# Moving two of the four weight sums of each mixed up-projection block from GpSimd to VectorE, with a new semaphore and renumbered sum counts

A Trainium2 kernel in raw Bass, reviewed for correctness before it was run.

## The reference

~~~python
import math
import jax, jax.numpy as jnp
from jax import lax
import numpy as np
D_MODEL = 1024
BATCH = 1
SEQ = 512
DEPTH = 2
MEM_LEN = 256
N_MIXERS = 2
N_A = (DEPTH + N_MIXERS - 1) // N_MIXERS
N_B = DEPTH // N_MIXERS
ROPE_THETA = 10000.0
NORM_EPS = 1e-6
DA_HEADS = D_MODEL // 128
DA_QK_DIM = 64
DA_V_DIM = 2 * DA_QK_DIM
DA_Q_BLOCK = 128
DB_PAIRS = ((128, 1), (512, 4), (2048, 16))
DB_SLOTS = 8
DB_HEAD_DIM = 128
DB_Q_BLOCK = 64
XA_HEADS = 4
XA_HEAD_DIM = D_MODEL // XA_HEADS
D_FF = 4 * D_MODEL
kernel_name = 'hybrid_diff_dilated_encoder'
def rms_norm(x, g):
    xf = x.astype(jnp.float32)
    y = xf * lax.rsqrt(jnp.mean(xf * xf, axis=-1, keepdims=True) + NORM_EPS)
    return (y * g.astype(jnp.float32)).astype(x.dtype)
def rope(t, positions):
    dh = t.shape[-1]
    inv = ROPE_THETA ** (-jnp.arange(0, dh, 2, dtype=jnp.float32) / dh)
    ang = positions.astype(jnp.float32)[..., None] * inv
    ang = ang.reshape(ang.shape[:2] + (1,) * (t.ndim - 3) + (dh // 2,))
    cos, sin = jnp.cos(ang), jnp.sin(ang)
    tf = t.astype(jnp.float32)
    t1, t2 = tf[..., : dh // 2], tf[..., dh // 2:]
    return jnp.concatenate([t1 * cos - t2 * sin, t1 * sin + t2 * cos], axis=-1).astype(t.dtype)
def diff_attention(h, positions, w_qkv, lam, subln_g, w_o, lambda_init):
    B, S, _ = h.shape
    H, dq, dv = DA_HEADS, DA_QK_DIM, DA_V_DIM
    qkv = h @ w_qkv
    q, k, v = jnp.split(qkv, [H * 2 * dq, 2 * H * 2 * dq], axis=-1)
    q = rope(q.reshape(B, S, H, 2, dq), positions)
    k = rope(k.reshape(B, S, H, 2, dq), positions)
    v = v.reshape(B, S, H, dv)
    lamf = lam.astype(jnp.float32)
    lam_full = jnp.exp(jnp.sum(lamf[0] * lamf[1])) - jnp.exp(jnp.sum(lamf[2] * lamf[3])) + lambda_init
    nblk = S // DA_Q_BLOCK
    qb = q.reshape(B, nblk, DA_Q_BLOCK, H, 2, dq).transpose(1, 0, 2, 3, 4, 5)
    scale = dq ** -0.5
    def block(qi):
        s = jnp.einsum('bqhcd,bkhcd->bhcqk', qi, k).astype(jnp.float32) * scale
        p = jax.nn.softmax(s, axis=-1)
        a = (p[:, :, 0] - lam_full * p[:, :, 1]).astype(v.dtype)
        return jnp.einsum('bhqk,bkhd->bqhd', a, v)
    o = lax.map(block, qb)
    o = o.transpose(1, 0, 2, 3, 4).reshape(B, S, H, dv)
    o = rms_norm(o, subln_g) * (1.0 - lambda_init)
    return o.reshape(B, S, H * dv) @ w_o
def banded_attention(q, k, v, radius):
    N, L, H, Dh = q.shape
    QB = DB_Q_BLOCK
    nb = -(-L // QB)
    Lp = nb * QB
    KB = QB + 2 * radius
    q = jnp.pad(q, ((0, 0), (0, Lp - L), (0, 0), (0, 0)))
    kpad = ((0, 0), (radius, Lp - L + radius), (0, 0), (0, 0))
    k = jnp.pad(k, kpad)
    v = jnp.pad(v, kpad)
    idx = (jnp.arange(nb) * QB)[:, None] + jnp.arange(KB)[None, :]
    kb = k[:, idx]
    vb = v[:, idx]
    qb = q.reshape(N, nb, QB, H, Dh)
    rel = jnp.arange(KB)[None, :] - radius - jnp.arange(QB)[:, None]
    key_pos = idx - radius
    mask = (jnp.abs(rel) <= radius)[None] & ((key_pos >= 0) & (key_pos < L))[:, None, :]
    s = jnp.einsum('nbqhd,nbkhd->nbhqk', qb, kb).astype(jnp.float32) * (Dh ** -0.5)
    s = jnp.where(mask[None, :, None], s, -jnp.inf)
    m = jnp.max(s, axis=-1, keepdims=True)
    p = jnp.exp(s - m)
    den = jnp.sum(p, axis=-1, keepdims=True)
    o = jnp.einsum('nbhqk,nbkhd->nbqhd', (p / den).astype(v.dtype), vb)
    lse = (m + jnp.log(den))[..., 0]
    o = o.reshape(N, Lp, H, Dh)[:, :L]
    lse = lse.transpose(0, 1, 3, 2).reshape(N, Lp, H)[:, :L]
    return o, lse
def dilated_group(q, k, v, dilation, radius):
    B, S, H, Dh = q.shape
    L = S // dilation
    def split(t):
        return t.reshape(B, L, dilation, H, Dh).transpose(0, 2, 1, 3, 4).reshape(B * dilation, L, H, Dh)
    o, lse = banded_attention(split(q), split(k), split(v), radius)
    o = o.reshape(B, dilation, L, H, Dh).transpose(0, 2, 1, 3, 4).reshape(B, S, H, Dh)
    lse = lse.reshape(B, dilation, L, H).transpose(0, 2, 1, 3).reshape(B, S, H)
    return o, lse
def dilated_attention(h, positions, w_qkv, w_o):
    B, S, _ = h.shape
    G, H, Dh = len(DB_PAIRS), DB_SLOTS, DB_HEAD_DIM
    qkv = (h @ w_qkv).reshape(B, S, 3, G, H, Dh)
    q = rope(qkv[:, :, 0], positions)
    k = rope(qkv[:, :, 1], positions)
    v = qkv[:, :, 2]
    outs, lses = [], []
    for g, (window, dil) in enumerate(DB_PAIRS):
        o, lse = dilated_group(q[:, :, g], k[:, :, g], v[:, :, g], dil, (window // 2) // dil)
        outs.append(o)
        lses.append(lse)
    wts = jax.nn.softmax(jnp.stack(lses), axis=0)
    o = jnp.einsum('gbsh,gbshd->bshd', wts, jnp.stack(outs).astype(jnp.float32)).astype(h.dtype)
    return o.reshape(B, S, H * Dh) @ w_o
def memory_cross_attention(h, mem, mem_g, wq, wkv, wo):
    B, S, _ = h.shape
    H, Dh = XA_HEADS, XA_HEAD_DIM
    M = mem.shape[1]
    mn = rms_norm(mem, mem_g)
    q = (h @ wq).reshape(B, S, H, Dh)
    kv = (mn @ wkv).reshape(B, M, 2, H, Dh)
    s = jnp.einsum('bqhd,bkhd->bhqk', q, kv[:, :, 0]).astype(jnp.float32) * (Dh ** -0.5)
    p = jax.nn.softmax(s, axis=-1).astype(h.dtype)
    o = jnp.einsum('bhqk,bkhd->bqhd', p, kv[:, :, 1])
    return o.reshape(B, S, H * Dh) @ wo
def squared_relu_mlp(h, w_up, w_down):
    return jnp.square(jax.nn.relu(h @ w_up)) @ w_down
def setup_inputs(seed: int = 0) -> dict:
    key = jax.random.key(seed)
    ks = jax.random.split(key, 24)
    def gain(k, shape):
        return 1.0 + 0.05 * jax.random.normal(k, shape, jnp.float32)
    def weight(k, shape, fan_in):
        return jax.random.normal(k, shape, jnp.float32) * (fan_in ** -0.5)
    D = D_MODEL
    da_w = DA_HEADS * DA_V_DIM
    db_w = len(DB_PAIRS) * DB_SLOTS * DB_HEAD_DIM
    xa_w = XA_HEADS * XA_HEAD_DIM
    x = jax.random.normal(ks[0], (BATCH, SEQ, D), jnp.float32)
    mem = jax.random.normal(ks[1], (BATCH, MEM_LEN, D), jnp.float32)
    positions = (jnp.arange(SEQ, dtype=jnp.int32)[None, :]
                 + jax.random.randint(ks[2], (BATCH, 1), 0, 1024, dtype=jnp.int32))
    return {
        'x': x,
        'mem': mem,
        'positions': positions,
        'mix_pre_g': gain(ks[3], (DEPTH, D)),
        'mix_post_g': gain(ks[4], (DEPTH, D)),
        'da_w_qkv': weight(ks[5], (N_A, D, 3 * da_w), D),
        'da_lambda': 0.1 * jax.random.normal(ks[6], (N_A, 4, DA_QK_DIM), jnp.float32),
        'da_subln_g': gain(ks[7], (N_A, DA_V_DIM)),
        'da_w_o': weight(ks[8], (N_A, da_w, D), da_w),
        'db_w_qkv': weight(ks[9], (N_B, D, 3 * db_w), D),
        'db_w_o': weight(ks[10], (N_B, DB_SLOTS * DB_HEAD_DIM, D), DB_SLOTS * DB_HEAD_DIM),
        'xa_pre_g': gain(ks[11], (DEPTH, D)),
        'mem_g': gain(ks[12], (DEPTH, D)),
        'xa_wq': weight(ks[13], (DEPTH, D, xa_w), D),
        'xa_wkv': weight(ks[14], (DEPTH, D, 2 * xa_w), D),
        'xa_wo': weight(ks[15], (DEPTH, xa_w, D), xa_w),
        'xa_post_g': gain(ks[16], (DEPTH, D)),
        'ffn_pre_g': gain(ks[17], (DEPTH, D)),
        'w_up': weight(ks[18], (DEPTH, D, D_FF), D),
        'w_down': weight(ks[19], (DEPTH, D_FF, D), D_FF),
        'ffn_post_g': gain(ks[20], (DEPTH, D)),
    }
def reference(x, mem, positions, mix_pre_g, mix_post_g, da_w_qkv, da_lambda, da_subln_g, da_w_o,
              db_w_qkv, db_w_o, xa_pre_g, mem_g, xa_wq, xa_wkv, xa_wo, xa_post_g,
              ffn_pre_g, w_up, w_down, ffn_post_g):
    for i in range(DEPTH):
        j = i // N_MIXERS
        h = rms_norm(x, mix_pre_g[i])
        if i % N_MIXERS == 0:
            lambda_init = 0.8 - 0.6 * math.exp(-0.3 * i)
            mix = diff_attention(h, positions, da_w_qkv[j], da_lambda[j], da_subln_g[j], da_w_o[j], lambda_init)
        else:
            mix = dilated_attention(h, positions, db_w_qkv[j], db_w_o[j])
        x = x + rms_norm(mix, mix_post_g[i])
        h = rms_norm(x, xa_pre_g[i])
        x = x + rms_norm(memory_cross_attention(h, mem, mem_g[i], xa_wq[i], xa_wkv[i], xa_wo[i]), xa_post_g[i])
        h = rms_norm(x, ffn_pre_g[i])
        x = x + rms_norm(squared_relu_mlp(h, w_up[i], w_down[i]), ffn_post_g[i])
    return x
_drawn_inputs = setup_inputs
def setup_inputs(seed=0):
    import zlib
    import numpy as np
    out = dict(_drawn_inputs(seed))
    spreads = {}
    factors = {}
    for name, (base, spread) in spreads.items():
        noise = np.random.default_rng([zlib.crc32(name.encode()), seed]).standard_normal(out[name].shape)
        drawn = base * np.exp(spread * noise) if base else spread * noise
        out[name] = __import__('jax').numpy.asarray(drawn.astype(out[name].dtype))
    for name, factor in factors.items():
        out[name] = (out[name] * factor).astype(out[name].dtype)
    return out
~~~

## The kernel before

This version passed the check below.

Parts that the change does not touch are left out, as marked.

~~~python
import math
from contextlib import ExitStack
import numpy as np
import concourse.bass as bass
from concourse import mybir
D = 1024
S = 512
MEM = 256
P = 128
KT = D // P
NB = 512
EPS = 1e-6
THETA = 10000.0
DA_HEADS, DA_DQ = 8, 64
LAMBDA_INIT = 0.8 - 0.6 * math.exp(-0.3 * 0)
GROUPS, DB_DH = 3, 128
HALF = 4
DIL = 4
RADIUS = 64
XA_HEADS, XA_DH = 4, 256
XB = XA_DH // P
FF = 4 * D
CHUNKS = FF // D
MASKED = -1.0e37
LAYER_GAINS = ["mix_pre_g", "mix_post_g", "xa_pre_g", "mem_g", "xa_post_g", "ffn_pre_g", "ffn_post_g"]
# ... lines 26 to 48 left out
UNITS, TOTAL_UNITS = numbered(
    ["qkv0", "o0", "kv0", "xq0", "xo0", "ff0", "qkv1a", "qkv1b", "o1", "kv1", "xq1", "xo1", "ff1"],
    [6, 2, 4, 2, 2, 2 * CHUNKS + 2, 3 * GROUPS, 3 * GROUPS, 2, 4, 2, 2, 2 * CHUNKS + 2])
SPLIT_NAMES = ["pre0", "o0", "mem0", "xpre0", "xo0", "fpre0", "ff0", "pre1", "o1", "mem1", "xpre1", "xo1",
               "fpre1", "ff1"]
SPLITS, _ = numbered(SPLIT_NAMES, [KT * CHUNKS if n.startswith("ff") else KT for n in SPLIT_NAMES])
STAGED_NAMES = [n for n in SPLIT_NAMES if n[:2] in ("me", "ff")]
STAGED, _ = numbered(STAGED_NAMES, [KT * CHUNKS if n.startswith("ff") else KT for n in STAGED_NAMES])
STAT_NAMES = ["pre0", "mem0", "mix0", "xpre0", "xa0", "fpre0", "ff0",
              "pre1", "mix1", "xpre1", "xa1", "fpre1", "ff1"]
STATS, _ = numbered(STAT_NAMES, [1] * len(STAT_NAMES))
STAT_BEFORE = {"pre0": UNITS["qkv0"] + 1, "mem0": UNITS["o0"], "ff0": UNITS["qkv1a"], "pre1": UNITS["qkv1a"] + 1, "ff1": TOTAL_UNITS}
for _l in "01":
    STAT_BEFORE.update({"mix" + _l: UNITS["kv" + _l], "xpre" + _l: UNITS["xq" + _l] + 1,
                        "xa" + _l: UNITS["ff" + _l], "fpre" + _l: UNITS["ff" + _l] + 1})
PLAN = [(None, None), (None, None), (0, None), (1, None), (None, 0), (2, None), (None, 1), (3, None), (None, 2),
        (4, None), (None, 3), (5, None), (None, 4), (6, None), (None, 5), (7, None),
        (None, 6), (None, 7), (None, 8)]
FIRST_PLANNED = PLAN.index((0, None))
X_LOADS = [(0, 1), (1, 2)] + [(k, k + 2) for k in range(2, KT, 2)]
FIRST_PAIRS = {0: (0,), 2: (1,), 3: (2,), 4: (3,)}
BOUNDARIES = {"xa0": 0, "ff0": 1, "xa1": 2, "ff1": 3}
HALVED = (0, 1, 2)
HALVES = (slice(0, S // 2), slice(S // 2, S))
FRONT, BACK = HALVES
COLUMN_TILE = 32
WARM_MATMULS = 12
FRONT_PAIRS = {1: 1, 3: 2, 6: 3}
LATE_TILES = range(KT // 2, KT)
PRODUCTS = 7
QUARTER = P * HALF
MIXED_UNITS = 2 * (CHUNKS - 1)
P_A11, P_T2, P_T1, P_T3, P_A21, P_T4, P_A22 = range(PRODUCTS)
BANK_OF = (0, 1, 2, 3, 0, 3, 2)
SUMS, FIRSTS, JOINS = 4, 2, 4
SUM_OF = {P_T2: 2, P_T1: 1, P_T3: 4, P_A22: 3}
FOLDED = 7
NEVER = 9
UPPER, LOWER = slice(0, HALF), slice(HALF, KT)
INPUT_QUARTERS = ((UPPER, FRONT), (LOWER, FRONT), (LOWER, BACK))
SUM_QUARTERS = ((UPPER, FRONT), (UPPER, BACK), (LOWER, BACK), (LOWER, FRONT))
A11, A21, A22 = range(3)
LINE_PAD = 176
LATE_RESTS = ((), (2, 3), (4, 5), ())
REGION = 9 * KT * 256
T1, T3, T2, T4 = range(4)
SUMMED_BY_DVE = {"xpre0": 7, "fpre0": 6, "pre1": 6, "xpre1": 7, "fpre1": 6}
POOLED = {n: SUMMED_BY_DVE.get(n, 4 if n[:2] in ("xa", "ff") else 1 if n == "pre0" else KT) for n in STAT_NAMES}
def summed(name, k=None):
    before = sum(POOLED[n] - 1 for n in STAT_NAMES[:STATS[name]] if (n in SUMMED_BY_DVE) == (name in SUMMED_BY_DVE))
    return before + (POOLED[name] - 1 if k is None else k)
def stat_bank(name):
    return 4 * (STAT_BEFORE[name] % 2) + 3
def banks_out(u, m, ii=0, nb=4):
    return ii * 4 + (4 * (u // 2) + (m + 1) * (4 // nb))
def by_residue(ap):
    return ap.rearrange("p (r l) -> p r l", r=DIL)
def tile_of(ap, t):
    if t < DIL - 1:
        return by_residue(ap)[:, :, 16 + 32 * t:48 + 32 * t]
    return ap.rearrange("p (r c i) -> p r c i", r=DIL, i=16)[:, :, 0::7, :]
def residue(ap, r):
    return ap.rearrange("p (l r) -> p r l", r=DIL)[:, r]
def build(nc, x, mem, positions, gains, consts, lam, subln_g, da_w_qkv, da_w_o, db_w_qkv, db_w_o,
          xa_wq, xa_wkv, xa_wo, w_up, w_down, out):
    f32, f32r, bf16, i32 = mybir.dt.float32, mybir.dt.float32r, mybir.dt.bfloat16, mybir.dt.int32
    ACT = mybir.ActivationFunctionType
    ALU = mybir.AluOpType
    AX = mybir.AxisListType
    def tiles(w):
        return w.rearrange("(r a p) (n c) -> r n p a c", a=2, p=P, c=NB)
    with ExitStack() as ctx:
        def sb(name, shape, dt=f32, scope=ctx):
            return scope.enter_context(nc.sbuf_tensor(name, shape, dt))
        def sem(name):
            return ctx.enter_context(nc.semaphore(name))
# ... lines 125 to 193 left out
        ps = ctx.enter_context(nc.psum_tensor("ps", [P, 8, NB], f32))
        spare = sq[:, :, :].rearrange("p k s -> p (k s)")
        half_row = half[:, :, :].rearrange("p n s -> p (n s)")
        sums_at = ((spare, 0), (spare, QUARTER), (spare, 2 * QUARTER)), ((half_row, 0), (half_row, QUARTER), (spare, 3328))
        def mixed_temp(b, n):
            row, at = sums_at[b % 2][n]
            return row[:, at:at + QUARTER].rearrange("p (t c) -> p t c", t=HALF)
# ... lines 201 to 203 left out
        stage_row = stage[:, :, :].rearrange("p n s -> p (n s)")
        def quarters(j):
            return raw[:, j].rearrange("p a c -> p (a c)").rearrange("p (t c) -> p t c", t=HALF)
        def slot(weights, i):
            flat = weights[:, :, :, :].rearrange("p j a c -> p (j a c)")
            return flat[:, i * QUARTER:(i + 1) * QUARTER].rearrange("p (t c) -> p t c", t=HALF)
        def mixed_source(b, i):
            upper, lower = quarters(2 * (b % 2)), quarters(2 * (b % 2) + 1)
            s2, s1, s4 = [mixed_temp(b, n) for n in range(3)]
            return (upper[:, :, 0:P], s2, s1, upper[:, :, P:2 * P], lower[:, :, 0:P], lower[:, :, P:2 * P], s4)[i]
        def of_block(b, per, at, ii=0):
            return ii * (4 * per) + (per * b + at)
        def first_tile(b):
# ... lines 217 to 223 left out
        bank_out = [sem("bank_out0"), sem("bank_out1")]
        hi_ready = sem("hi_ready")
        lo_ready = sem("lo_ready")
        staged = sem("staged")
        sq_ready = sem("sq_ready")
        sq_summed = sem("sq_summed")
        stat_done = sem("stat_done")
        ln_done = sem("ln_done")
        rstd_ready = sem("rstd_ready")
        y_scaled = sem("y_scaled")
        x_ready = sem("x_ready")
        sq_summed_dve = sem("sq_summed_dve")
        y_cleared = sem("y_cleared")
        front_done = sem("front_done")
        share_front = sem("share_front")
        sq_front = sem("sq_front")
        sq_parts = sem("sq_parts")
        sq_gathered = sem("sq_gathered")
        stat_front = sem("stat_front")
        ln_front = sem("ln_front")
        rstd_front = sem("rstd_front")
        y_front = sem("y_front")
        x_front = sem("x_front")
        hi_front = sem("hi_front")
        lo_front = sem("lo_front")
        mixed_loaded = [sem(f"mixed_loaded{j}") for j in range(4)]
        mixed_sum = sem("mixed_sum")
        mixed_hi = sem("mixed_hi")
        mixed_lo = sem("mixed_lo")
        product_done = sem("product_done")
        first_read = sem("first_read")
        product_joined = sem("product_joined")
        hidden_relu = sem("hidden_relu")
        folded_base = sem("folded_base")
        folded_hi = sem("folded_hi")
        folded_sum = sem("folded_sum")
        folded_lo = sem("folded_lo")
        rope_done = sem("rope_done")
        sub_sq = sem("sub_sq")
        sub_stat = sem("sub_stat")
        sub_ln = sem("sub_ln")
        sub_rstd = sem("sub_rstd")
        sub_y = sem("sub_y")
        cols_done = sem("cols_done")
        cols_read = sem("cols_read")
        tables_scaled = sem("tables_scaled")
        x_loaded = [sem(f"x_loaded{j}") for j in range(len(X_LOADS))]
        gain_loaded = sem("gain_loaded")
        small_loaded = sem("small_loaded")
        mem_loaded = sem("mem_loaded")
        dve_step = sem("dve_step")
        constants = sem("constants")
        phase_ready = sem("phase_ready")
        mask_step = sem("mask_step")
        angles = sem("angles")
# ... lines 279 to 334 left out
        def _(sp):
            def block_read(b, j, ii):
                sp.wait_ge(mixed_lo, of_block(b, PRODUCTS, (P_T4 if j % 2 else P_T3) + 1, ii))
            def load_mixed(layer, n, ii=0, last_unit=None):
                w = w_up[layer].rearrange("(h t p) (b c) -> h b p t c", t=HALF, p=P, c=2 * P)
                for j in range(4):
# ... lines 341 to 345 left out
                    src = w[bass.ds(j % 2, 1), bass.ds(ii * 4 + (4 * (n // 2 + 1) + 2 * (n % 2) + j // 2), 1)]
                    sp.dma_start(quarters(j), src[0, 0]).then_inc(mixed_loaded[j], 16)
            def load_unit(u, w, row_pair, col, ii=0, pairs=range(4), mixed=None):
                for j in pairs:
# ... lines 350 to 421 left out
        def _(pool):
            sums = 0
            def square_sum(name, k, squares):
                nonlocal sums
                if k == 0:
                    return
                pool.wait_ge(sq_ready, KT * STATS[name] + k + 1)
                pool.wait_ge(sq_summed, sums)
                nc.gpsimd.tensor_tensor(squares[:, 0, :], squares[:, 0, :], squares[:, k, :],
                                        ALU.add).then_inc(sq_summed, 1)
                sums += 1
                assert sums == summed(name, k)
            nc.gpsimd.memset(ones[:, :], 1.0).then_inc(constants, 1)
            nc.gpsimd.memset(eps[:, :], EPS).then_inc(constants, 1)
            nc.gpsimd.memset(ident[:, :], 0.0).then_inc(constants, 1)
            pool.wait_ge(constants, 3)
            nc.gpsimd.affine_select(out=ident[:, :], in_=ident[:, :], compare_op=ALU.not_equal, fill=1.0,
                                    base=0, pattern=[[-1, P]], channel_multiplier=1).then_inc(constants, 1)
            def build_masks():
                steps = 0
                def fits(part, rows, base, slope, pattern, fill=MASKED):
                    nonlocal steps
                    pool.wait_ge(mask_step, steps)
                    nc.gpsimd.affine_select(out=part[rows], in_=part[rows], compare_op=ALU.is_ge, fill=fill,
                                            base=base, pattern=pattern,
                                            channel_multiplier=slope).then_inc(mask_step, 1)
                    steps += 1
                def copied(part, source):
                    nonlocal steps
                    pool.wait_ge(mask_step, steps)
                    nc.gpsimd.tensor_copy(part, source).then_inc(mask_step, 1)
                    steps += 1
                nc.gpsimd.memset(mask[:, :, :], 0.0).then_inc(mask_step, 1)
                steps += 1
                last, dil = DIL - 1, slice(2 * P, 3 * P)
# ... lines 457 to 475 left out
                for t in range(1, last):
                    copied(mask[:, t, 0:2 * P], mask[:, 0, 0:2 * P])
                pool.wait_ge(mask_step, steps)
                nc.gpsimd.tensor_tensor(mask[:, last, dil], mask[:, last, dil], mask[:, last, 3 * P:4 * P],
                                        ALU.add).then_inc(mask_step, 1)
                steps += 1
                pool.wait_ge(phase_ready, 1)
                for t in range(DIL):
                    for a in range(2):
# ... lines 485 to 487 left out
            def rope_sum(value, parity, dst, n):
                pool.wait_ge(bank_out[parity], value)
                nc.gpsimd.tensor_tensor(dst, dst, half[:, n % 2:n % 2 + 1, :], ALU.add).then_inc(rope_done, 1)
            def by_token(dst):
                return [(dst, lambda ap: ap)]
            def by_residue(dst):
                return [(dst.rearrange("p o (r l) -> p o l r", r=DIL),
                         lambda ap: ap.rearrange("p o (l r) -> p o l r", r=DIL))]
            def by_tile(dst):
                split = (DIL - 1) * P
                return [(dst[:, :, 0:split].rearrange("p o (t r j) -> p (o t) j r", r=DIL, j=32),
                         lambda ap: ap[:, :, 64:64 + split].rearrange("p o (t j r) -> p (o t) j r", r=DIL, j=32)),
                        (dst[:, :, split:S].rearrange("p o (r c i) -> p (o c) i r", r=DIL, i=16),
                         lambda ap: ap.rearrange("p o (c i r) -> p (o c) i r", i=16, r=DIL)[:, 0::7])]
            def rope_sum_placed(value, parity, dst, n, placed):
                pool.wait_ge(bank_out[parity], value)
                for part, source in placed(dst):
                    last = nc.gpsimd.tensor_tensor(part, source(stage[:, n % 2:n % 2 + 1, :]),
                                                   source(half[:, n % 2:n % 2 + 1, :]), ALU.add)
                last.then_inc(rope_done, 1)
            def mixed_sums(layer, n, ii=0):
                for s in range(2):
                    b = 2 * (MIXED_UNITS * layer + n) + s
                    upper, lower = quarters(2 * s), quarters(2 * s + 1)
                    w11, w21, w12, w22 = upper[:, :, 0:P], upper[:, :, P:2 * P], lower[:, :, 0:P], lower[:, :, P:2 * P]
                    loads = ii * 32 + 16 * (MIXED_UNITS * layer + n + 1)
                    pool.wait_ge(mixed_loaded[2 * s], loads)
                    pool.wait_ge(mixed_loaded[2 * s + 1], loads)
                    s2_sb, s1_sb, s4_sb = [mixed_temp(b, t) for t in range(3)]
                    if b > 1:
                        pool.wait_ge(mixed_lo, of_block(b - 2, PRODUCTS, P_A22 + 1, ii))
                    nc.gpsimd.tensor_tensor(s1_sb, w21, w22, ALU.add).then_inc(mixed_sum, 1)
                    pool.wait_ge(mixed_sum, of_block(b, SUMS, 1, ii))
                    nc.gpsimd.tensor_tensor(s2_sb, s1_sb, w11, ALU.subtract).then_inc(mixed_sum, 1)
                    pool.wait_ge(mixed_sum, of_block(b, SUMS, 2, ii))
                    nc.gpsimd.tensor_tensor(s4_sb, w12, s2_sb, ALU.subtract).then_inc(mixed_sum, 1)
                    nc.gpsimd.tensor_tensor(w21, w11, w21, ALU.subtract).then_inc(mixed_sum, 1)
            for n in range(16):
                u = UNITS["qkv0"] + n // 4
                dst = (q0 if n < 8 else k0)[:, n % 8:n % 8 + 1, :]
                rope_sum(banks_out(u, n % 4), u % 2, dst, n)
            for layer in range(2):
                if layer == 0:
                    for k in range(KT):
                        square_sum("mem0", k, mem_sq)
                for k in range(POOLED[f"mix{layer}"]):
                    square_sum(f"mix{layer}", k, sq)
                if layer == 0:
                    build_masks()
                for k in range(POOLED[f"xa{layer}"]):
                    square_sum(f"xa{layer}", k, sq)
                wait_added(pool, 3 * layer + 1, KT - 1)
                pool.wait_ge(rstd_ready, STATS[f"fpre{layer}"] + 1)
                nc.gpsimd.memset(y_sb[:, :, :], 0.0).then_inc(y_cleared, 1)
                pool.wait_ge(folded_lo, FOLDED * (layer + 1))
                mixed_sums(layer, 0)
                with pool.Fori(0, CHUNKS - 2) as c:
                    for n in (1, 2):
                        mixed_sums(layer, n, c)
                mixed_sums(layer, MIXED_UNITS - 1)
                for k in range(POOLED[f"ff{layer}"]):
                    square_sum(f"ff{layer}", k, sq)
                if layer == 0:
                    for name in ("qkv1a", "qkv1b"):
                        u = UNITS[name]
                        def rope_sums(kind, g, ii):
                            for m in range(HALF):
                                rope_sum_placed(banks_out(u + kind, m, ii), (u + kind) % 2,
                                                (k1 if kind % 2 else q1)[:, g, m, :], m,
                                                (by_tile, by_token, by_tile, by_residue)[kind])
                        for kind in range(2):
                            rope_sums(kind, slice(0, 1), 0)
                        with pool.Fori(0, GROUPS - 1) as g:
                            for kind in range(2, 4):
                                rope_sums(kind, bass.ds(g + 1, 1), g)
        @block.scalar
        def _(act):
            def heads_of(g, ii=0, mixed=None):
                act.wait_ge(raw_loaded[g % 4], ii * 32 + 16 * (g // 4 + 1))
                if mixed is not None:
                    act.wait_ge(product_done, of_block(mixed, PRODUCTS, min(2 * (g % 4) + 2, PRODUCTS), ii))
                elif g >= 4:
                    v, j = divmod(g - 4, 4)
                    if j < 3:
                        act.wait_ge(pair_used, ii * 6 + (3 * v + j + 1))
                    else:
                        act.wait_ge(bank_done, ii * 8 + 4 * (v + 1))
                nc.scalar.activation(w_hi[:, g % 4], raw[:, g % 4], ACT.Copy).then_inc(w_hi_ready, 1)
            def mixed_head(b, i, ii=0, after_unit=None):
                if i in SUM_OF:
                    act.wait_ge(mixed_sum, of_block(b, SUMS, SUM_OF[i], ii))
                else:
                    act.wait_ge(mixed_loaded[2 * (b % 2) + (i != P_A11)], ii * 32 + 16 * (b // 2 + 1))
                if after_unit is None:
                    act.wait_ge(product_done, of_block(b - 1, PRODUCTS, i + 1, ii))
                elif i < PRODUCTS - 1:
                    act.wait_ge(pair_used, ii * 6 + (3 * after_unit + i // 2 + 1))
                else:
                    act.wait_ge(bank_done, ii * 8 + (4 * after_unit + 4))
                nc.scalar.activation(slot(w_hi, i), mixed_source(b, i), ACT.Copy).then_inc(mixed_hi, 1)
            def hidden_squares(b, layer, ii=0):
                n = first_tile(b)
                m, tile = n % KT, ii * KT + n
                first, split = STAGED[f"ff{layer}"], SPLITS[f"ff{layer}"]
                act.wait_ge(product_joined, of_block(b, JOINS, JOINS, ii))
                nc.scalar.activation(hidden_sb[:, S // 2:2 * S], hidden_sb[:, S // 2:2 * S], ACT.Relu).then_inc(hidden_relu, 1)
                act.wait_ge(hidden_relu, of_block(b, 1, 1, ii))
                act.wait_ge(first_read, of_block(b, FIRSTS, FIRSTS, ii))
                act.wait_ge(hi_ready, ii * KT + (split + n))
                act.wait_ge(lo_ready, ii * KT + (split + n))
                nc.scalar.activation(stage_row, hidden_sb, ACT.Square).then_inc(staged, 2)
                act.wait_ge(staged, ii * KT + (first + n + 2))
                nc.scalar.activation(ff_hi[:, m:m + 2, :], stage[:, :, :], ACT.Copy).then_inc(hi_ready, 2)
            def mixed_block(b, layer, ii=0, next_unit=None, follows=True):
                bank = ps[:, 4 * (b % 2), 0:S // 2]
                n = first_tile(b)
                for i in range(PRODUCTS):
                    if i in (P_A11, P_A21):
                        act.wait_ge(product_done, of_block(b, PRODUCTS, i + 1, ii))
                    if i == P_A11:
                        if b > 0:
                            act.wait_ge(product_joined, of_block(b - 1, JOINS, 1, ii))
                        nc.scalar.activation(first_sb, bank, ACT.Copy).then_inc(first_read, 1)
                    if i == P_A21:
# ... lines 612 to 971 left out
                unit(v, None, after=b + 1, tables_of=1 if layer == 0 else None)
                v += 1
                for j in range(2):
                    heads_of(4 * v + 2 + j)
                    for k in (2 * j, 2 * j + 1):
                        act.wait_ge(bank_out[(v - 1) % 2], banks_out(v - 1, k))
                        nc.scalar.activation(sq[:, k, :], y_sb[:, k, :], ACT.Square).then_inc(sq_ready, 1)
                def share_square_front(k):
                    act.wait_ge(share_front, 4 * layer + k - 3)
                    nc.scalar.activation(sq[:, k, FRONT], y_sb[:, k, FRONT], ACT.Square).then_inc(sq_front, 1)
                def share_square_back(k):
                    act.wait_ge(bank_out[v % 2], banks_out(v, k - 4))
                    nc.scalar.activation(sq[:, k, BACK], y_sb[:, k, BACK], ACT.Square).then_inc(sq_ready, 1)
                boundary(f"ff{layer}", 2, 1 if layer == 0 else None, "mix_pre_g", v,
                         share_square_front, share_square_back, 3)
        @block.vector
        def _(dve):
            steps = 0
            def step(ins):
                nonlocal steps
                steps += 1
                ins.then_inc(dve_step, 1)
                dve.wait_ge(dve_step, steps)
            def rests_of(g, ii=0):
                dve.wait_ge(w_hi_ready, ii * 8 + (g + 1))
                nc.vector.tensor_tensor(w_lo[:, g % 4], raw[:, g % 4], w_hi[:, g % 4].bitcast(f32),
                                        ALU.subtract).then_inc(w_lo_ready, 1)
            def mixed_rest(b, i, ii=0):
                dve.wait_ge(mixed_hi, of_block(b, PRODUCTS, i + 1, ii))
                nc.vector.tensor_tensor(slot(w_lo, i), mixed_source(b, i), slot(w_hi, i).bitcast(f32),
                                        ALU.subtract).then_inc(mixed_lo, 1)
            def hidden_rests(b, layer, ii=0):
                n = first_tile(b)
                m = n % KT
                dve.wait_ge(hi_ready, ii * KT + (SPLITS[f"ff{layer}"] + n + 2))
                nc.vector.tensor_tensor(ff_lo[:, m:m + 2, :], stage[:, :, :], ff_hi[:, m:m + 2, :].bitcast(f32),
                                        ALU.subtract).then_inc(lo_ready, 2)
            def mixed_block(b, layer, ii=0, next_unit=None, follows=True):
                banks = [ps[:, 4 * (b % 2) + n, 0:S // 2] for n in range(4)]
                u2, u3 = joined[:, 0:S // 2], joined[:, S // 2:S]
                for i in range(PRODUCTS):
                    if i == 0:
                        mixed_rest(b, PRODUCTS - 1, ii)
                    if i in (P_T2, P_T3, P_A22):
                        dve.wait_ge(product_done, of_block(b, PRODUCTS, i + 1, ii))
                    if i == P_T2:
                        dve.wait_ge(first_read, of_block(b, FIRSTS, 1, ii))
                        if b > 0:
                            dve.wait_ge(product_joined, of_block(b - 1, JOINS, JOINS, ii))
                        nc.vector.tensor_tensor(u2, first_sb, banks[1], ALU.add).then_inc(product_joined, 1)
                    if i == P_T3:
                        dve.wait_ge(product_joined, of_block(b, JOINS, 1, ii))
                        nc.vector.tensor_tensor(u3, u2, banks[3], ALU.add).then_inc(product_joined, 1)
                        dve.wait_ge(product_joined, of_block(b, JOINS, 2, ii))
                        dve.wait_ge(staged, ii * KT + (STAGED[f"ff{layer}"] + first_tile(b)))
                        nc.vector.tensor_tensor(hidden_sb[:, 3 * S // 2:2 * S], u3, banks[2],
                                                ALU.add).then_inc(product_joined, 1)
                    if i == P_A22:
                        nc.vector.tensor_tensor(hidden_sb[:, S // 2:3 * S // 2].rearrange("p (n s) -> p n s", n=2),
                                                u2.rearrange("p (n s) -> p n s", n=1).broadcast_to([P, 2, S // 2]),
                                                ps[:, 4 * (b % 2) + 2:4 * (b % 2) + 4, 0:S // 2],
                                                ALU.add).then_inc(product_joined, 1)
                    if next_unit is None and i >= 1:
                        mixed_rest(b + 1, i - 1, ii)
# ... lines 1036 to 1084 left out
            def rest(name, k, dst_lo, hi, source):
                dve.wait_ge(hi_ready, SPLITS[name] + k + 1)
                nc.vector.tensor_tensor(dst_lo, source, hi.bitcast(f32), ALU.subtract).then_inc(lo_ready, 1)
            def stage_free(name, k):
                n = SPLITS[name] + k - 1
# ... lines 1090 to 1102 left out
            def post_normed(post, layer, gains_name, i):
# ... lines 1104 to 1116 left out
                nc.vector.tensor_tensor(x_sb[:, i, :], x_sb[:, i, :], y_sb[:, i, :],
                                        ALU.add).then_inc(x_ready, 1)
            def normed_rest(name, layer, gains_name, k, x_new):
                x_new(k)
                dve.wait_ge(hi_ready, SPLITS[name] + k + 1)
                nc.vector.scalar_tensor_tensor(act_lo[:, k, :], x_sb[:, k, :], gcol(layer, gains_name, k),
                                               act_hi[:, k, :].bitcast(f32), ALU.mult,
                                               ALU.subtract).then_inc(lo_ready, 1)
            def square_sum(name, k):
                if 1 <= k < POOLED[name]:
                    dve.wait_ge(sq_ready, KT * STATS[name] + k + 1)
                    if k > 1:
                        dve.wait_ge(sq_summed_dve, summed(name, k - 1))
                    nc.vector.tensor_tensor(sq[:, 0, :], sq[:, 0, :], sq[:, k, :], ALU.add).then_inc(sq_summed_dve, 1)
            def renew(post, layer, gains_name, i, name=None, next_layer=None, next_gains=None, s=None):
                if i is not None:
# ... lines 1133 to 1136 left out
            def post_normed_front(b, post, layer, gains_name, i):
# ... lines 1138 to 1143 left out
                nc.vector.tensor_tensor(x_sb[:, i, FRONT], x_sb[:, i, FRONT], y_sb[:, i, FRONT],
                                        ALU.add).then_inc(x_front, 1)
            def post_normed_back(post, layer, gains_name, i):
                nonlocal scalings_of_y
# ... lines 1148 to 1159 left out
                nc.vector.tensor_tensor(x_sb[:, i, BACK], x_sb[:, i, BACK], y_sb[:, i, BACK],
                                        ALU.add).then_inc(x_ready, 1)
            def normed_rest_front(b, layer, gains_name, k):
                dve.wait_ge(hi_front, KT * HALVED.index(b) + k + 1)
                nc.vector.scalar_tensor_tensor(act_lo[:, k, FRONT], x_sb[:, k, FRONT], gcol(layer, gains_name, k),
                                               act_hi[:, k, FRONT].bitcast(f32), ALU.mult,
                                               ALU.subtract).then_inc(lo_front, 1)
            def normed_rest_back(post, name, layer, gains_name, k):
                wait_added(dve, post, k)
                dve.wait_ge(hi_ready, SPLITS[name] + k + 1)
                nc.vector.scalar_tensor_tensor(act_lo[:, k, BACK], x_sb[:, k, BACK], gcol(layer, gains_name, k),
                                               act_hi[:, k, BACK].bitcast(f32), ALU.mult,
                                               ALU.subtract).then_inc(lo_ready, 1)
            def boundary(stat, post, layer, gains_name, name, next_layer, next_gains, v, share_back=None):
                b = BOUNDARIES[stat]
# ... lines 1175 to 1228 left out
            def reduced_angles(layer):
# ... lines 1230 to 1234 left out
                step(nc.vector.scalar_tensor_tensor(turns, r, -1.0, r, ALU.mult, ALU.max))
                nc.vector.tensor_scalar(cosine, turns, -1.0, math.pi / 2, ALU.mult, ALU.add).then_inc(angles, 1)
            def attention(a, take, probs, steps, *events):
                def mid(ins):
# ... lines 1239 to 1284 left out
            def probs_diff(a, t, mid):
# ... lines 1286 to 1290 left out
                nc.vector.scalar_tensor_tensor(e[:, 0:S], e[:, 0:S], s[:, 6:7], e[:, S:2 * S], ALU.mult,
                                               ALU.add).then_inc(a.probs, 1)
            dve.wait_ge(gain_loaded, 16)
            def x_is_loaded(k):
# ... lines 1295 to 1309 left out
            def prepare():
# ... lines 1311 to 1317 left out
                for n in range(2):
                    nc.vector.tensor_reduce(lam_w[:, n:n + 1], lam_sb[:, 2 * n, :], AX.X, ALU.add).then_inc(lam_sums, 1)
                dve.wait_ge(constants, 4)
                step(nc.vector.tensor_reduce(phase4[:, :], ident[:, :].rearrange("p (a b) -> p b a", b=DIL), AX.X, ALU.add))
                nc.vector.tensor_scalar(phase4[:, :], phase4[:, :], -MASKED, MASKED, ALU.mult,
                                        ALU.add).then_inc(phase_ready, 1)
            u = UNITS["qkv0"]
            scalings_at = {0: lambda: scale_tables(0, DA_DQ ** -0.5), 2: lambda: unscale_tables(DA_DQ ** 0.5)}
# ... lines 1326 to 1356 left out
            for layer in range(2):
# ... lines 1358 to 1448 left out
                def square_rest(n, c):
                    dve.wait_ge(hi_ready, c * KT + (split + n + 1))
                    nc.vector.tensor_tensor(ff_lo[:, n, :], stage[:, n % 2, :], ff_hi[:, n, :].bitcast(f32),
                                            ALU.subtract).then_inc(lo_ready, 1)
                def share_of(u, down, c=0):
                    v = u + down
                    def bank(m):
# ... lines 1456 to 1458 left out
                        nc.vector.tensor_tensor(tile, ps[:, 4 * (v % 2) + m, :], tile,
                                                ALU.add).then_inc(bank_out[v % 2], 1)
                    return bank
                def first_bank(m):
# ... lines 1463 to 1470 left out
                def inputs_and_sums(j):
                    if j == 1:
                        for n, (rows, cols) in enumerate(INPUT_QUARTERS):
                            dve.wait_ge(folded_hi, FOLDED * layer + n + 1)
                            nc.vector.tensor_tensor(quarter_lo[:, n], sq[:, rows, cols], quarter_hi[:, n].bitcast(f32),
                                                    ALU.subtract).then_inc(folded_lo, 1)
                        a11, a12, a22, a21 = [sq[:, rows, cols] for rows, cols in SUM_QUARTERS]
                        dve.wait_ge(folded_lo, FOLDED * layer + 3)
                        for n, (dst, left, right) in enumerate(((a11, a12, a11), (a12, a22, a12), (a22, a22, a11), (a21, a21, a22))):
                            dve.wait_ge(folded_sum, 4 * layer + n)
                            nc.vector.tensor_tensor(dst, left, right, ALU.subtract).then_inc(folded_sum, 1)
                def folded_rests(j):
                    if j == 1:
                        for n, (rows, cols) in enumerate(SUM_QUARTERS):
                            dve.wait_ge(folded_hi, FOLDED * layer + 3 + n + 1)
                            nc.vector.tensor_tensor(t_lo[:, n], sq[:, rows, cols], t_hi[:, n].bitcast(f32),
                                                    ALU.subtract).then_inc(folded_lo, 1)
                unit(u, first_bank, done=4, second=0)
                dve.wait_ge(y_cleared, layer + 1)
# ... lines 1490 to 1511 left out
                def last_share(m, n, out_sem):
                    tile = y_sb[:, 4 + m, HALVES[n]]
                    dve.wait_ge(bank_out[v % 2], banks_out(v - 2, m))
                    nc.vector.tensor_tensor(tile, half_bank(v, m, n), tile, ALU.add).then_inc(out_sem, 1)
                def share_back(m):
                    dve.wait_ge(bank_done, 4 * v + (m | 1) + 1)
# ... lines 1518 to 1526 left out
        def _(pe):
# ... lines 1528 to 1577 left out
            def block_out(b, ii):
                pe.wait_ge(first_read, of_block(b, FIRSTS, FIRSTS, ii))
                pe.wait_ge(product_joined, of_block(b, JOINS, JOINS, ii))
            def mixed_unit(layer, n, ii=0, after_units=None):
                inputs = {P_A11: (quarter_hi[:, A11], quarter_lo[:, A11]), P_T2: (t_hi[:, T2], t_lo[:, T2]),
# ... lines 1583 to 1585 left out
                for s in range(2):
# ... lines 1587 to 1592 left out
                    for i in range(PRODUCTS):
                        pe.wait_ge(mixed_lo, of_block(b, PRODUCTS, i + 1, ii))
                        if i == P_A21:
                            pe.wait_ge(first_read, of_block(b, FIRSTS, 1, ii))
                        if i == P_T4:
                            pe.wait_ge(product_joined, of_block(b, JOINS, 2, ii))
                        if i == P_A22:
                            pe.wait_ge(product_joined, of_block(b, JOINS, 3, ii))
                        bank = ps[:, 4 * s + BANK_OF[i], 0:S // 2]
                        wh, wl = slot(w_hi, i), slot(w_lo, i)
# ... lines 1603 to 1925 left out
MASK_STEPS = 1 + DIL * 16 + 2 + 1 + 2 * DIL
def kernel(**inputs):
# ... lines 1928 to 1948 left out
    for name, value in arrays.items():
        aps[name] = nc.dram_tensor(f"in_{name}", value.shape, mybir.dt.from_np(value.dtype), kind="ExternalInput").ap()
    out = nc.dram_tensor("out_0", (P, KT, S), mybir.dt.float32, kind="ExternalOutput").ap()
# ... lines 1952 to 1956 left out
~~~

## The change

The seven-product block scheme forms four sums of weight quarters per block, and GpSimd did all four one after another. The change gives `s1 = w21 + w22` and `s2 = s1 - w11` to VectorE, just before the block's first rest, and counts them on `plain_sum`. GpSimd keeps `w21 = w11 - w21` and `s4 = w12 - s2`, in the order in which ScalarE needs them. The T1 and T2 heads wait on `plain_sum`, and the T3 and A22 heads on the renumbered `mixed_sum`, so early products no longer wait for GpSimd's chain.

~~~diff
--- before.py
+++ after.py
@@ -79,10 +79,11 @@
 QUARTER = P * HALF
 MIXED_UNITS = 2 * (CHUNKS - 1)
 P_A11, P_T2, P_T1, P_T3, P_A21, P_T4, P_A22 = range(PRODUCTS)
 BANK_OF = (0, 1, 2, 3, 0, 3, 2)
-SUMS, FIRSTS, JOINS = 4, 2, 4
-SUM_OF = {P_T2: 2, P_T1: 1, P_T3: 4, P_A22: 3}
+SUMS, PLAIN_SUMS, FIRSTS, JOINS = 2, 2, 2, 4
+SUM_OF = {P_T3: 1, P_A22: 2}
+PLAIN_SUM_OF = {P_T1: 1, P_T2: 2}
 FOLDED = 7
 NEVER = 9
 UPPER, LOWER = slice(0, HALF), slice(HALF, KT)
 INPUT_QUARTERS = ((UPPER, FRONT), (LOWER, FRONT), (LOWER, BACK))
@@ -247,8 +248,9 @@
         hi_front = sem("hi_front")
         lo_front = sem("lo_front")
         mixed_loaded = [sem(f"mixed_loaded{j}") for j in range(4)]
         mixed_sum = sem("mixed_sum")
+        plain_sum = sem("plain_sum")
         mixed_hi = sem("mixed_hi")
         mixed_lo = sem("mixed_lo")
         product_done = sem("product_done")
         first_read = sem("first_read")
@@ -515,14 +517,11 @@
                     pool.wait_ge(mixed_loaded[2 * s + 1], loads)
                     s2_sb, s1_sb, s4_sb = [mixed_temp(b, t) for t in range(3)]
                     if b > 1:
                         pool.wait_ge(mixed_lo, of_block(b - 2, PRODUCTS, P_A22 + 1, ii))
-                    nc.gpsimd.tensor_tensor(s1_sb, w21, w22, ALU.add).then_inc(mixed_sum, 1)
-                    pool.wait_ge(mixed_sum, of_block(b, SUMS, 1, ii))
-                    nc.gpsimd.tensor_tensor(s2_sb, s1_sb, w11, ALU.subtract).then_inc(mixed_sum, 1)
-                    pool.wait_ge(mixed_sum, of_block(b, SUMS, 2, ii))
+                    pool.wait_ge(plain_sum, of_block(b, PLAIN_SUMS, PLAIN_SUMS, ii))
+                    nc.gpsimd.tensor_tensor(w21, w11, w21, ALU.subtract).then_inc(mixed_sum, 1)
                     nc.gpsimd.tensor_tensor(s4_sb, w12, s2_sb, ALU.subtract).then_inc(mixed_sum, 1)
-                    nc.gpsimd.tensor_tensor(w21, w11, w21, ALU.subtract).then_inc(mixed_sum, 1)
             for n in range(16):
                 u = UNITS["qkv0"] + n // 4
                 dst = (q0 if n < 8 else k0)[:, n % 8:n % 8 + 1, :]
                 rope_sum(banks_out(u, n % 4), u % 2, dst, n)
@@ -575,8 +574,10 @@
                 nc.scalar.activation(w_hi[:, g % 4], raw[:, g % 4], ACT.Copy).then_inc(w_hi_ready, 1)
             def mixed_head(b, i, ii=0, after_unit=None):
                 if i in SUM_OF:
                     act.wait_ge(mixed_sum, of_block(b, SUMS, SUM_OF[i], ii))
+                elif i in PLAIN_SUM_OF:
+                    act.wait_ge(plain_sum, of_block(b, PLAIN_SUMS, PLAIN_SUM_OF[i], ii))
                 else:
                     act.wait_ge(mixed_loaded[2 * (b % 2) + (i != P_A11)], ii * 32 + 16 * (b // 2 + 1))
                 if after_unit is None:
                     act.wait_ge(product_done, of_block(b - 1, PRODUCTS, i + 1, ii))
@@ -995,9 +996,19 @@
             def rests_of(g, ii=0):
                 dve.wait_ge(w_hi_ready, ii * 8 + (g + 1))
                 nc.vector.tensor_tensor(w_lo[:, g % 4], raw[:, g % 4], w_hi[:, g % 4].bitcast(f32),
                                         ALU.subtract).then_inc(w_lo_ready, 1)
+            def plain_sums(b, ii):
+                upper, lower = quarters(2 * (b % 2)), quarters(2 * (b % 2) + 1)
+                s2, s1 = [mixed_temp(b, n) for n in range(2)]
+                for j in range(2):
+                    dve.wait_ge(mixed_loaded[2 * (b % 2) + j], ii * 32 + 16 * (b // 2 + 1))
+                nc.vector.tensor_tensor(s1, upper[:, :, P:2 * P], lower[:, :, P:2 * P], ALU.add).then_inc(plain_sum, 1)
+                dve.wait_ge(plain_sum, of_block(b, PLAIN_SUMS, 1, ii))
+                nc.vector.tensor_tensor(s2, s1, upper[:, :, 0:P], ALU.subtract).then_inc(plain_sum, 1)
             def mixed_rest(b, i, ii=0):
+                if i == P_A11:
+                    plain_sums(b, ii)
                 dve.wait_ge(mixed_hi, of_block(b, PRODUCTS, i + 1, ii))
                 nc.vector.tensor_tensor(slot(w_lo, i), mixed_source(b, i), slot(w_hi, i).bitcast(f32),
                                         ALU.subtract).then_inc(mixed_lo, 1)
             def hidden_rests(b, layer, ii=0):
~~~

## The check

The check is the build for the chip, then a run in the instruction-level simulator with its race detector on. The run must end, and the outputs must be finite and agree with the reference within bounds. The ways it can end:

A. it passes
B. a data race: two accesses to the same memory (SBUF, PSUM or DRAM) that nothing orders, a PSUM bank conflict among them
C. a semaphore race: a wait that different increments can meet, or an increment or clear that is not ordered with a wait and can change what the wait sees
D. deadlock or hang: instructions wait on each other for ever, whether the build finds the cycle, the simulator stops, or the run times out
E. NaN or inf turns up in an output or on the way
F. wrong values: finite, but they differ from the reference by more than the check allows
G. a read of memory that was never written or still holds another tile's data, or an access out of bounds
H. the build refuses the kernel: no space, an operand or instruction that the hardware rules do not allow, or a check of the builder such as low-precision accumulation
I. the chip stops the program with an error

## The review, before the run

**Counts.** `PLAIN_SUMS` is 2, and `plain_sums` increments twice per block. It is called once per block, from `mixed_rest` at `i == P_A11`. `of_block` scales by 4 blocks per loop trip, so `plain_sum` and `mixed_sum` each advance by 8 per trip. The DVE threshold `ii * 32 + 16 * (b // 2 + 1)` is the one ACT already uses. `SUM_OF = {P_T3: 1, P_A22: 2}` matches GpSimd's new order, with w21 first and s4 second. The counts are safe.

**s1 and s2, read after write.** The second DVE sum waits for `plain_sum` 1 of its block. GpSimd waits for 2 before it reads s2 or overwrites w21, which s1 reads. Heads T1 and T2 wait for 1 and 2. Safe.

**s1 and s2, reuse two blocks later.** `plain_sums` lacks GpSimd's old `mixed_lo` wait. Its readers in block b-2, outside `plain_sums` itself, are the ACT heads, the DVE rests and GpSimd's s4. The DVE rest of A22 in b-2 waits for `mixed_hi`, whose head waited for s4's increment. That rest precedes `plain_sums(b)` in DVE order. The rests of T1 and T2 also return through the reload and `mixed_loaded`. Safe.

**s4 buffer.** GpSimd still waits for the A22 rest of b-2. Safe.

**First block of a layer.** GpSimd waits for `FOLDED * (layer + 1)` before touching `sq`; DVE now writes `sq` columns 0 to 1023 on program order alone. This holds only if `folded_rests` precedes `mixed_rest(0, P_A11)` on DVE. That call site is not shown, so a doubt remains.

**Deadlock.** ACT's T2 head now needs DVE to pass its T2 join of block b-1. That join needs `first_read` and the second product, both obtainable earlier. The lower load needs only earlier rests. The hidden placement of `hidden_rests` against `hidden_squares` leaves a small risk.

**Raw quarters, the least trusted place.** SP reloads a quarter after `block_read`: `(P_T4 if j % 2 else P_T3) + 1` on `mixed_lo`. A lower quarter is therefore released by the T4 rest, count 7b+6. Its readers are:
- s1, closed by `plain_sum`;
- the A21 and T4 heads and rests, closed by DVE order and `mixed_hi`;
- GpSimd's `s4_sb = w12 - s2_sb`, where w12 is `lower[:, :, 0:P]`.

Before the change, s4 was sum 3 and the T3 head waited for sum 4. Any T3 or T4 rest therefore implied that s4 had finished. Now w21 is sum 1, T3 waits only for 1, and s4 is sum 2. A21 and T4 are in neither map, so they wait only for `mixed_loaded` and the slot. Only the A22 head waits for s4, and it raises `mixed_hi` to 7b+7, one step past what the reload needs.

With b = 0: w21 gives `mixed_sum` 1, heads T3, A21 and T4 run, their rests bring `mixed_lo` to 6, and SP may start the DMA into `quarters(1)`. Nothing on that path has seen `mixed_sum` 2. The GpSimd read of w12 and the DMA write of the same bytes are unordered. The odd block has the same hole on `quarters(3)`, as does a regular `load_unit` that uses `block_read`.

In time, s4 probably finishes long before, so values would likely be right. A detector that follows waits and increments should still report it. The DMA page of the Trainium skill has any DMA wait made by the issuing sequencer before dispatch, so SP's `mixed_lo` wait is the only guard. The five hidden lines of `load_mixed` could hold another wait, but `block_read` is the guard defined for this purpose and it is unchanged.

The upper quarter is safe: w21 is sum 1, T3 waits for it, and `plain_sum` covers s1 and s2.

**Shapes, dtypes, numerics.** The views and arithmetic are the same as before, all starting at partition 0 in SBUF. One more semaphore should fit.

Chances: A 15, B 73, C 2, D 5, E 0.5, F 3, G 0.5, H 1, I 0.

Forecast: B

## The result

The version failed with a data race.

~~~text
RaceCondition: Single-core race (core 0)
WRITE(sq) without proper synchronization with prior op READ(sq) which is DVE instruction #536, but this WRITE is only synchronized with DVE instructions through #531.
Prior Instruction I-6003 : DVE TensorTensor wait:S[folded_hi]>=4 out=[dt.float32r@t_lo_set:[[4096, 128], [1, 1024]]] in=[dt.float32@sq_set:[[4096, 128], [512, 4], [1, 256]], dt.float32@t_hi_set:[[4096, 128], [1, 1024]]] op=AluOpType.subtract  update:S[folded_lo]++1
Current Instruction I-6012 : DVE TensorTensor wait:S[mixed_loaded1]>=16 out=[dt.float32@sq_set+512:[[4096, 128], [1, 512]]] in=[dt.float32@raw_set+128:[[4096, 128], [256, 4], [1, 128]], dt.float32@raw_set+1152:[[4096, 128], [256, 4], [1, 128]]] op=AluOpType.add  update:S[plain_sum]++1
~~~

## The repair

A later version passed the same check. Against the failing version:

~~~diff
--- before.py
+++ after.py
@@ -75,19 +75,19 @@
 WARM_MATMULS = 12
 FRONT_PAIRS = {1: 1, 3: 2, 6: 3}
 LATE_TILES = range(KT // 2, KT)
 PRODUCTS = 7
 QUARTER = P * HALF
 MIXED_UNITS = 2 * (CHUNKS - 1)
 P_A11, P_T2, P_T1, P_T3, P_A21, P_T4, P_A22 = range(PRODUCTS)
 BANK_OF = (0, 1, 2, 3, 0, 3, 2)
 SUMS, PLAIN_SUMS, FIRSTS, JOINS = 2, 2, 2, 4
-SUM_OF = {P_T3: 1, P_A22: 2}
+SUM_OF = {P_A22: 1, P_T3: 2}
 PLAIN_SUM_OF = {P_T1: 1, P_T2: 2}
 FOLDED = 7
 NEVER = 9
 UPPER, LOWER = slice(0, HALF), slice(HALF, KT)
 INPUT_QUARTERS = ((UPPER, FRONT), (LOWER, FRONT), (LOWER, BACK))
 SUM_QUARTERS = ((UPPER, FRONT), (UPPER, BACK), (LOWER, BACK), (LOWER, FRONT))
 A11, A21, A22 = range(3)
 LINE_PAD = 176
 LATE_RESTS = ((), (2, 3), (4, 5), ())
@@ -513,20 +513,20 @@
                     upper, lower = quarters(2 * s), quarters(2 * s + 1)
                     w11, w21, w12, w22 = upper[:, :, 0:P], upper[:, :, P:2 * P], lower[:, :, 0:P], lower[:, :, P:2 * P]
                     loads = ii * 32 + 16 * (MIXED_UNITS * layer + n + 1)
                     pool.wait_ge(mixed_loaded[2 * s], loads)
                     pool.wait_ge(mixed_loaded[2 * s + 1], loads)
                     s2_sb, s1_sb, s4_sb = [mixed_temp(b, t) for t in range(3)]
                     if b > 1:
                         pool.wait_ge(mixed_lo, of_block(b - 2, PRODUCTS, P_A22 + 1, ii))
                     pool.wait_ge(plain_sum, of_block(b, PLAIN_SUMS, PLAIN_SUMS, ii))
+                    nc.gpsimd.tensor_tensor(s4_sb, w12, s2_sb, ALU.subtract).then_inc(mixed_sum, 1)
                     nc.gpsimd.tensor_tensor(w21, w11, w21, ALU.subtract).then_inc(mixed_sum, 1)
-                    nc.gpsimd.tensor_tensor(s4_sb, w12, s2_sb, ALU.subtract).then_inc(mixed_sum, 1)
             for n in range(16):
                 u = UNITS["qkv0"] + n // 4
                 dst = (q0 if n < 8 else k0)[:, n % 8:n % 8 + 1, :]
                 rope_sum(banks_out(u, n % 4), u % 2, dst, n)
             for layer in range(2):
                 if layer == 0:
                     for k in range(KT):
                         square_sum("mem0", k, mem_sq)
                 for k in range(POOLED[f"mix{layer}"]):
@@ -994,18 +994,22 @@
                 ins.then_inc(dve_step, 1)
                 dve.wait_ge(dve_step, steps)
             def rests_of(g, ii=0):
                 dve.wait_ge(w_hi_ready, ii * 8 + (g + 1))
                 nc.vector.tensor_tensor(w_lo[:, g % 4], raw[:, g % 4], w_hi[:, g % 4].bitcast(f32),
                                         ALU.subtract).then_inc(w_lo_ready, 1)
             def plain_sums(b, ii):
                 upper, lower = quarters(2 * (b % 2)), quarters(2 * (b % 2) + 1)
                 s2, s1 = [mixed_temp(b, n) for n in range(2)]
+                if b % (2 * MIXED_UNITS) == 0:
+                    dve.wait_ge(folded_lo, FOLDED * (b // (2 * MIXED_UNITS) + 1))
+                if b > 1:
+                    dve.wait_ge(mixed_lo, of_block(b - 2, PRODUCTS, P_A22 + 1, ii))
                 for j in range(2):
                     dve.wait_ge(mixed_loaded[2 * (b % 2) + j], ii * 32 + 16 * (b // 2 + 1))
                 nc.vector.tensor_tensor(s1, upper[:, :, P:2 * P], lower[:, :, P:2 * P], ALU.add).then_inc(plain_sum, 1)
                 dve.wait_ge(plain_sum, of_block(b, PLAIN_SUMS, 1, ii))
                 nc.vector.tensor_tensor(s2, s1, upper[:, :, 0:P], ALU.subtract).then_inc(plain_sum, 1)
             def mixed_rest(b, i, ii=0):
                 if i == P_A11:
                     plain_sums(b, ii)
                 dve.wait_ge(mixed_hi, of_block(b, PRODUCTS, i + 1, ii))
~~~

## Which parts matter

Each of these was run through the same check:

- only the part of the repair at lines 84 to 84 (from `SUM_OF = {P_T3: 1, P_A22: 2}`) of the failing version: failed with a data race, as before
- only the part of the repair at lines 522 to 523 (from `nc.gpsimd.tensor_tensor(w21, w11, w21, ALU.subtract).then_inc(mixed_su`) of the failing version: failed with a data race, as before
- only the part of the repair at lines 1003 to 1003 (from `for j in range(2):`) of the failing version: failed with a data race ("RaceCondition: Single-core race (core 0) / WRITE(raw) without proper synchronization with prior op READ(raw) which is Pool instruction #121, but this WRITE is only synchronized with Pool instructions through #120. The current op is SDMA packets on HWDGE queue of SP (qSPDynamicHW) engines 0,1,2,3,4,5,6,7,8,9,10,11,12,13,14,15 (#96 on engine 0). / Prior Instruction I-1346 :  PL TensorTensor out=[dt.float32@sq_set+1024:[[4096, 128], [1, 512]]] in=[dt.float32@raw_set+1024:[[4096, 128], [256, 4], [1, 128]], dt.float32@sq_set:[[4096, 128], [1, 512]]] op=AluOpT")
- the repair without its part at lines 84 to 84 (from `SUM_OF = {P_T3: 1, P_A22: 2}`) of the failing version: failed with a data race ("RaceCondition: Single-core race (core 0) / READ(raw) without proper synchronization with prior op WRITE(raw) which is Pool instruction #121, but this READ is only synchronized with Pool instructions through #120. / Prior Instruction I-1346 :  PL TensorTensor out=[dt.float32@raw_set+128:[[4096, 128], [256, 4], [1, 128]]] in=[dt.float32@raw_set:[[4096, 128], [256, 4], [1, 128]], dt.float32@raw_set+128:[[4096, 128], [256, 4], [1, 128]]] op=AluOpType.subtract  update:S[mixed_sum]++1")
- the repair without its part at lines 522 to 523 (from `nc.gpsimd.tensor_tensor(w21, w11, w21, ALU.subtract).then_inc(mixed_su`) of the failing version: passed the check
- the repair without its part at lines 1003 to 1003 (from `for j in range(2):`) of the failing version: failed with a data race, as before

## Why

The change left two separate faults. Each is a data race, and the detector met the `sq` one first.

**The reported race.** The current instruction waits `mixed_loaded1 >= 16`. In `plain_sums` this is `j = 1` with `b = 0`, since `16 * (b // 2 + 1)` is 16. It writes `sq+512`, 512 elements wide. That is `s1`, because `sums_at[0][1]` is `(spare, QUARTER)`, `spare` is `sq` flattened, and `QUARTER` is 512.

The prior instruction waits `folded_hi >= 4`. That is `FOLDED * layer + 3 + n + 1` with `layer = 0` and `n = 0`, the first of the four `folded_rests`. It reads `sq[:, UPPER, FRONT]`, which is columns 0 to 255 of each of rows 0 to 3. Row 1 starts at element 512, so `s1` overwrites part of what was read.

Both run on VectorE, and the read comes earlier in code order. The detector does not count that as ordering. It wants a wait that proves #536 complete, and the writer's waits reach only #531. `folded_rests` does publish its completion on `folded_lo`, but `plain_sums` never waits on it.

Before the change, GpSimd wrote `s1` and `s2` behind `pool.wait_ge(folded_lo, FOLDED * (layer + 1))` and, for `b > 1`, a `mixed_lo` wait. The writes moved to VectorE and these guards stayed on GpSimd.

**The second race.** `SUM_OF = {P_T3: 1, P_A22: 2}` lets the T3 head run after `w21` alone. The A21 and T4 heads do not wait on `mixed_sum`, so the T4 rest can raise `mixed_lo` to 6 in block 0. That satisfies `block_read` for a lower quarter while `s4_sb = w12 - s2_sb` may still be reading `w12`. The run with only the `plain_sums` waits fails on that pair of accesses. The SP DMA writes `raw`, and the unsynchronised prior op is the Pool instruction that reads `raw_set+1024` and `sq_set` and writes `sq_set+1024`. That instruction is `s4` of an even block.

**The repair, by the runs.**
- The new waits in `plain_sums` remove the `sq` race. Without them the check fails as before. For `b = 0` the wait is `folded_lo >= 7`, which counts three input rests plus all four `folded_rests`.
- `SUM_OF = {P_A22: 1, P_T3: 2}` removes the `raw` race. T3 now waits for both GpSimd sums, so any later rest, T4 included, implies that `s4` has finished.
- Swapping the two GpSimd lines is not needed: the repair without the swap passed. T3 then still waits for both sums, and a pass there fits an A22 head that follows T3 on ScalarE.
- The swap without the map fails. T3 reads `upper[:, :, P:2 * P]`, the place of `w21`, after sum 1, which is then only `s4`. The message, as printed, shows an unordered read of `raw` against a Pool write at `raw_set+128`, which fits that head; the reader itself is not printed.

So, among the parts of this repair, the waits and the map line were each needed for this check to pass, and together they were enough.

**Not settled.** The part with the waits holds both the `folded_lo` and the `mixed_lo` wait, and no run separates them. The message concerns block 0, where only the first applies. The `b > 1` wait may be redundant, since the rests of T1 and T2 come before the counts on which `block_read` releases the reload (not run).

## On a chip

For the reported `sq` race no harm is shown: the stale data that the Trainium skill's VectorE page measures between unsynchronised instructions of one engine come from a read after a write, while this is a write after a read, with the rests `n = 1`, `n = 2` and `n = 3` in between by the code. The second race could do harm if SP's reload landed on `w12` while GpSimd was still reading it, which would depend on timing; this rests on the code and the detector, and no chip run is shown.

## The review in hindsight

The letter was right, and the place it trusted least is a real race. The two accesses at the end of its chain from `SUM_OF` through `mixed_lo` 6, the GpSimd read of `w12` and the DMA write over it, are the pair that the run with only the new waits reported.

It missed the race that came first. The step was: "DVE now writes `sq` columns 0 to 1023 on program order alone. This holds only if `folded_rests` precedes `mixed_rest(0, P_A11)` on DVE." The right buffer and the right pair were in hand, and the doubt was placed on a hidden call site. The call order was as hoped, and the check still failed. What went unchecked was whether program order on VectorE counts at all.

The visible code answers that. `inputs_and_sums` has VectorE wait on its own `folded_lo` at `FOLDED * layer + 3` before it overwrites the `sq` quarters that its own rests have just read. It then waits on its own `folded_sum` between subtractions, where one writes `a12` after the previous one read it. These are same-engine write-after-read guards.

The review's argument for reuse two blocks later is a different matter: it uses DVE order to carry forward a `mixed_hi` wait that VectorE has already passed, and takes the T1 and T2 rests through the reload. No run contradicts it.

## What to carry to other kernels

When a producer moves to another engine, list every wait that stood in front of it on the old engine and find each one again in front of its new place. Program order on VectorE did not count as ordering here: a later write over bytes that an earlier instruction of the same engine reads needed a wait that proved that reader complete.
When sums are reordered or renumbered, recheck every release that was only implied by the old order, such as a reload gated on a count that used to prove the last reader done. After one race is explained, keep looking, since the first report can hide another.
